# A change to a kernel

A Trainium2 kernel in Tile for eight cores. Each change is traced through the code before it is run; then its result is given, and at the end why.

## The inputs

From the reference program:

~~~python
D_MODEL = 1024
BATCH = 1
SEQ = 256
DEPTH = 2
POOL_WINDOWS = (2, 4, 8, 16)
N_POOL_GROUPS = 4
POOL_GROUP_DIM = 64
POOL_WIDTH = N_POOL_GROUPS * POOL_GROUP_DIM
DIFF_HEADS = 6
DIFF_HEAD_DIM = 64
DIFF_V_DIM = 2 * DIFF_HEAD_DIM
DIFF_QK = 2 * DIFF_HEADS * DIFF_HEAD_DIM
DIFF_WIDTH = DIFF_HEADS * DIFF_V_DIM
DIFF_QBLOCK = 128
CONV_CH = 256
CONV_WIDTH = 31
MOBA_HEADS = 6
MOBA_HEAD_DIM = 128
MOBA_WIDTH = MOBA_HEADS * MOBA_HEAD_DIM
MOBA_BLOCK = 256
MOBA_TOPK = 3
MOBA_QCHUNK = 16
MIX_WIDTH = POOL_WIDTH + DIFF_WIDTH
AB_IN = POOL_WIDTH + 2 * DIFF_QK + DIFF_WIDTH
CD_IN = 2 * CONV_CH + 3 * MOBA_WIDTH
D_FF = -(-8 * D_MODEL // (3 * 256)) * 256
N_AB = (DEPTH + 1) // 2
N_CD = DEPTH // 2
EPS = 1e-6
NEG = -1e30
kernel_name = "hybrid_pool_diffattn_conformer_moba_trunk"
_drawn_inputs = setup_float32
def setup_float32(seed: int = 0) -> dict:
    key = jax.random.key(0)
    ks = jax.random.split(key, 20)
    f32 = jnp.float32
    def nrm(k, shape, s):
        return jax.random.normal(k, shape, f32) * s
    return {
        "x": nrm(ks[0], (BATCH, SEQ, D_MODEL), 1.0),
        "norm_mix_g": 1.0 + nrm(ks[1], (DEPTH, D_MODEL), 0.02),
        "norm_ffn_g": 1.0 + nrm(ks[2], (DEPTH, D_MODEL), 0.02),
        "norm_final_g": 1.0 + nrm(ks[3], (D_MODEL,), 0.02),
        "ab_w_in": nrm(ks[4], (N_AB, D_MODEL, AB_IN), D_MODEL ** -0.5),
        "ab_w_out": nrm(ks[5], (N_AB, MIX_WIDTH, D_MODEL), MIX_WIDTH ** -0.5),
        "pool_w": nrm(ks[6], (N_AB, N_POOL_GROUPS, POOL_GROUP_DIM, POOL_GROUP_DIM), POOL_GROUP_DIM ** -0.5),
        "pool_scale": 1.0 + nrm(ks[7], (N_AB, POOL_WIDTH), 0.02),
        "diff_lambda": nrm(ks[8], (N_AB, 4, DIFF_HEAD_DIM), 0.1),
        "diff_subln_g": 1.0 + nrm(ks[9], (N_AB, DIFF_V_DIM), 0.02),
        "cd_w_in": nrm(ks[10], (N_CD, D_MODEL, CD_IN), D_MODEL ** -0.5),
        "cd_w_out": nrm(ks[11], (N_CD, MIX_WIDTH, D_MODEL), MIX_WIDTH ** -0.5),
        "conv_w": nrm(ks[12], (N_CD, CONV_WIDTH, CONV_CH), CONV_WIDTH ** -0.5),
        "conv_b": nrm(ks[13], (N_CD, CONV_CH), 0.02),
        "conv_ln_g": 1.0 + nrm(ks[14], (N_CD, CONV_CH), 0.02),
        "conv_ln_b": nrm(ks[15], (N_CD, CONV_CH), 0.02),
        "ffn_w_gate": nrm(ks[16], (DEPTH, D_MODEL, D_FF), D_MODEL ** -0.5),
        "ffn_w_up": nrm(ks[17], (DEPTH, D_MODEL, D_FF), D_MODEL ** -0.5),
        "ffn_w_down": nrm(ks[18], (DEPTH, D_FF, D_MODEL), D_FF ** -0.5),
    }
def setup_float32(seed=0):
    import zlib
    import numpy as np
    out = dict(_drawn_inputs(seed))
    spreads = {}
    factors = {'norm_ffn_g': 3.253,
     'norm_final_g': 3.013,
     'pool_scale': 7.182,
     'diff_subln_g': 3.933,
     'conv_b': 5.781,
     'conv_ln_g': 8.0,
     'conv_ln_b': 8.0}
    for name, (base, spread) in spreads.items():
        noise = np.random.default_rng([zlib.crc32(name.encode()), seed]).standard_normal(out[name].shape)
        drawn = base * np.exp(spread * noise) if base else spread * noise
        out[name] = __import__('jax').numpy.asarray(drawn.astype(out[name].dtype))
    for name, factor in factors.items():
        out[name] = (out[name] * factor).astype(out[name].dtype)
    return out
def setup_inputs():
    return {k: jnp.asarray(v).astype(jnp.bfloat16) for k, v in setup_float32(0).items()}
~~~

## The kernel

This version passes the check below.

~~~python
import numpy as np
import ml_dtypes
import concourse.bass as bass
from concourse import mybir
AF = mybir.ActivationFunctionType
ALU = mybir.AluOpType
AX = mybir.AxisListType
BF = mybir.dt.bfloat16
F32 = mybir.dt.float32
ALL = ("core_a", "core_b", "hbm")
EPS = 1e-6
WINDOWS = (2, 4, 8, 16)
def input_shard_spec():
    return {
        "ab_w_out": (None, None, ALL),
        "cd_w_out": (None, None, ALL),
        "ffn_w_gate": (None, None, ALL),
        "ffn_w_up": (None, None, ALL),
        "ffn_w_down": (None, ALL, None),
    }
def _bf(a):
    return np.ascontiguousarray(a.astype(ml_dtypes.bfloat16))
def _consts():
    i = np.arange(128)
    ident = np.eye(128, dtype=np.float32)
    mask = np.where(i[None, :] <= i[:, None], 0.0, -1e30).astype(np.float32)
    c1 = _bf(np.concatenate([ident, mask], axis=1))
    bands = []
    s, t = i[:, None], i[None, :]
    for w in WINDOWS:
        inside = ((t - s) >= 0) & ((t - s) < w)
        first = np.where(inside, 1.0 / np.minimum(t + 1, w), 0.0) - ident
        own = np.where(inside, 1.0 / w, 0.0) - ident
        prev = np.where((t + 128 - s) < w, 1.0 / w, 0.0)
        bands += [first, own, prev]
    cband = _bf(np.concatenate(bands, axis=1))
    wide = np.zeros((128, 15 * 128), np.float32)
    wide[:, 7 * 128:8 * 128] = ident
    sel = np.zeros((128, 8, 128), np.float32)
    for p in range(128):
        for c in range(8):
            sel[p, c, (p % 16) * 8 + c] = 1.0
    same = (i[:, None] // 8 == i[None, :] // 8).astype(np.float32)
    spread = (np.arange(8)[:, None] == (i[None, :] % 8)).astype(np.float32)
    return dict(c1=c1, cband=cband, wide=_bf(wide), sel=_bf(sel.reshape(128, 1024)),
                same=np.ascontiguousarray(same), spread=_bf(spread))
def kernel(tc, ins, outs):
    nc = tc.nc
    groups = [list(range(8))]
    pid = nc.partition_id()
    cst = {k: nc.inline_tensor(v, name="cst_" + k) for k, v in _consts().items()}
    x = ins["x"][0]
    out = outs[0][0]
    from contextlib import ExitStack
    with ExitStack() as es:
        pool = es.enter_context(tc.sbuf_pool(name="sbuf", bufs=1))
        wk = es.enter_context(tc.sbuf_pool(name="work", bufs=2))
        pa = es.enter_context(tc.psum_pool(name="pacc", bufs=4))
        pt = es.enter_context(tc.psum_pool(name="ptr", bufs=2))
        ps = es.enter_context(tc.psum_pool(name="pst", bufs=2))
        names = ["y0", "h0", "r0", "n0", "y1", "h1"]
        land = {(n, X): pool.tile([128, 8, 128], BF, name=f"l_{n}_{X}") for n in names for X in (0, 1)}
        for X in (0, 1):
            land["r1", X] = pool.tile([128, 1024], BF, name=f"l_r1_{X}")
            land["o", X] = pool.tile([128, 8, 128], BF, name=f"l_o_{X}")
        xt = [pool.tile([128, 1024], BF, name=f"x{X}") for X in (0, 1)]
        for X in (0, 1):
            nc.sync.dma_start(out=xt[X][:], in_=x[X * 128:(X + 1) * 128, :])
        keys = [(n, X) for n in names + ["r1", "o"] for X in (0, 1)]
        with tc.collective(replica_groups=groups, shared_outs=[land[k][:] for k in keys], sems=len(keys)) as cc:
            sem = dict(zip(keys, cc.sems))
            def prog(role):
                _role(nc, tc, cc, sem, land, pool, wk, pa, pt, ps, ins, cst, xt, x, out, pid, role)
            with tc.If(pid == 0) as c0:
                prog(0)
            with c0.Else():
                with tc.If(pid == 1) as c1:
                    prog(1)
                with c1.Else():
                    prog(2)
def _role(nc, tc, cc, sem, land, pool, wk, pa, pt, ps, ins, cst, xt, x, out, pid, role):
    attn = role == 2
    mm = nc.tensor.matmul
    act = nc.scalar.activation
    V = nc.vector
    nc.scalar.preload_act_table_set("natural_log_exp_and_others")
    def sb(shape, dtype, name):
        return pool.tile(shape, dtype, name=f"{name}")
    def tmp(shape, dtype, tag):
        return wk.tile(shape, dtype, name=tag)
    def acc(n=512):
        return pa.tile([128, n], F32, name="acc")
    def tr(n=1024):
        return pt.tile([128, n], BF, name="tr")
    def small(n=512):
        return ps.tile([128, n], F32, name="st")
    c1 = sb([128, 256], BF, "c1")
    nc.scalar.dma_start(out=c1[:], in_=cst["c1"][:, :])
    ident, mask = c1[:, 0:128], c1[:, 128:256]
    nv = 33 if attn else 103
    vr = sb([128, 128], BF, "vr")
    nc.scalar.dma_start(out=vr[0:16, :], in_=ins["norm_mix_g"][:, :].rearrange("a (k p) -> (a k) p", p=128))
    nc.scalar.dma_start(out=vr[16:32, :], in_=ins["norm_ffn_g"][:, :].rearrange("a (k p) -> (a k) p", p=128))
    nc.scalar.dma_start(out=vr[32:33, :], in_=ins["diff_subln_g"][:, :])
    if not attn:
        for r0, n in ((33, "pool_scale"), (35, "conv_b"), (37, "conv_ln_g"), (39, "conv_ln_b")):
            nc.scalar.dma_start(out=vr[r0:r0 + 2, :], in_=ins[n][:, :].rearrange("a (k p) -> (a k) p", p=128))
        nc.scalar.dma_start(out=vr[41:103, :], in_=ins["conv_w"][0].rearrange("a (k p) -> (a k) p", p=128))
    def wload(eng, name, src, k=8):
        f = src.shape[1]
        t = sb([128, k, f], BF, name)
        eng.dma_start(out=t[:], in_=src.rearrange("(k p) f -> p k f", p=128))
        return t
    w0, w1 = ins["ab_w_in"][0], ins["cd_w_in"][0]
    if attn:
        win0 = sb([128, 8, 384], BF, "win0")
        for j, base in enumerate((256 - 256, 256 + 768 - 256, 256 + 1536 - 256)):
            nc.sync.dma_start(
                out=win0[:, :, j * 128:(j + 1) * 128],
                in_=w0[:, bass.ds(pid * 128 + base, 128)].rearrange("(k p) f -> p k f", p=128))
    else:
        win0 = wload(nc.sync, "win0", w0[:, role * 128:(role + 1) * 128])
    xc = sb([128, 2, 128], BF, "xc")
    xcol = x[:, bass.ds(pid * 128, 128)] if attn else x[:, role * 128:(role + 1) * 128]
    nc.sync.dma_start(out=xc[:], in_=xcol.rearrange("(k p) f -> p k f", p=128))
    if attn:
        lam_r = sb([128, 256], BF, "lam_r")
        nc.scalar.dma_start(out=lam_r[:], in_=ins["diff_lambda"][:, :, :].rearrange("a b c -> a (b c)").partition_broadcast(128)
                            if False else ins["diff_lambda"][0].flatten().partition_broadcast(128))
    else:
        bands = sb([128, 2, 3, 128], BF, "bands")
        nc.scalar.dma_start(out=bands[:], in_=cst["cband"][:, role * 768:(role + 1) * 768].rearrange("p (g k t) -> p g k t", g=2, k=3))
        pw = sb([128, 128], BF, "pw")
        nc.gpsimd.memset(pw[:], 0.0)
        for g in (0, 1):
            nc.scalar.dma_start(out=pw[g * 64:(g + 1) * 64, g * 64:(g + 1) * 64], in_=ins["pool_w"][0, 2 * role + g])
    wo0 = wload(nc.sync, "wo0", ins["ab_w_out"][0])
    wg, wu, wd = [None, None], [None, None], [None, None]
    def load_ffn(l):
        wg[l] = wload(nc.sync, f"wg{l}", ins["ffn_w_gate"][l])
        wu[l] = wload(nc.sync, f"wu{l}", ins["ffn_w_up"][l])
        d = ins["ffn_w_down"][l]
        t = sb([128, 3, 1024], BF, f"wd{l}")
        nc.sync.dma_start(out=t[:, 0:2, :], in_=d[0:256, :].rearrange("(k p) f -> p k f", p=128))
        nc.sync.dma_start(out=t[0:96, 2, :], in_=d[256:352, :])
        wd[l] = t
    load_ffn(0)
    if attn:
        win1 = sb([128, 8, 384], BF, "win1")
        for j, base in enumerate((512 - 256, 512 + 768 - 256, 512 + 1536 - 256)):
            nc.sync.dma_start(
                out=win1[:, :, j * 128:(j + 1) * 128],
                in_=w1[:, bass.ds(pid * 128 + base, 128)].rearrange("(k p) f -> p k f", p=128))
    else:
        win1 = wload(nc.sync, "win1", w1[:, 0:512])
    wo1 = wload(nc.sync, "wo1", ins["cd_w_out"][0])
    load_ffn(1)
    er = sb([128, 1024], BF, "er")
    wide = cst["wide"]
    nc.sync.dma_start(out=er[:], in_=wide[:, bass.ds(896 - pid * 128, 1024)] if attn else wide[:, 896 - role * 128:1920 - role * 128])
    sel = sb([128, 8, 128], BF, "sel")
    nc.sync.dma_start(out=sel[:], in_=cst["sel"][:, :].rearrange("p (c m) -> p c m", c=8))
    same = sb([128, 128], F32, "same")
    nc.sync.dma_start(out=same[:], in_=cst["same"][:, :])
    spread = sb([8, 128], BF, "spread")
    nc.sync.dma_start(out=spread[:], in_=cst["spread"][:, :])
    g8 = sb([8, 128], BF, "g8")
    nc.sync.dma_start(out=g8[:], in_=ins["norm_final_g"][:].rearrange("(c f) -> c f", f=128))
    ones = sb([128, 128], BF, "ones")
    V.memset(ones[:], 1.0)
    eps = sb([128, 1], F32, "eps")
    V.memset(eps[:], EPS)
    vp = tr()
    nc.tensor.transpose(vp[:, 0:nv], vr[0:nv, :], ident[0:nv, 0:nv])
    vec = sb([128, 104], F32, "vec")
    V.tensor_copy(vec[:, 0:nv], vp[:, 0:nv])
    if attn:
        gsub = sb([128, 1], F32, "gsub")
        V.tensor_scalar(gsub[:], vec[:, 32:33], 0.8, None, op0=ALU.mult)
        lp = sb([128, 2, 64], F32, "lp")
        lr = lam_r[:].rearrange("p (a b c) -> p a b c", a=2, b=2)
        V.tensor_tensor(lp[:], lr[:, :, 0, :], lr[:, :, 1, :], op=ALU.mult)
        ls = sb([128, 2], F32, "ls")
        V.tensor_reduce(ls[:], lp[:], axis=AX.X, op=ALU.add)
        le = sb([128, 2], F32, "le")
        act(le[:], ls[:], AF.Exp)
        nlam = sb([128, 1], F32, "nlam")
        V.scalar_tensor_tensor(nlam[:], le[:, 1:2], -0.2, le[:, 0:1], op0=ALU.add, op1=ALU.subtract)
    def fold(eng, w, col):
        for k in range(8):
            eng.tensor_scalar(w[:, k, :], w[:, k, :], vec[:, col + k:col + k + 1], None, op0=ALU.mult)
    h = [sb([128, 128], F32, f"h{X}") for X in (0, 1)]
    xcp = tr()
    for X in (0, 1):
        nc.tensor.transpose(xcp[:, X * 128:(X + 1) * 128], xc[:, X, :], ident)
    for X in (0, 1):
        V.tensor_copy(h[X][:], xcp[:, X * 128:(X + 1) * 128])
    def send(key, src, **pat):
        inc = cc.remote_dma_broadcast_einops(land[key][:], src, remote_sem=sem[key], **pat)
        cc.wait_inc(sem[key], inc, acquire=[land[key][:]])
    def gather(n, X, src):
        send((n, X), src, repeat="R p f -> S p R f")
    def token_stats(src, want):
        sq = tmp([128, 8, 128], BF, "sq")
        act(sq[:, 0:3, :], src[:, 0:3, :], AF.Square)
        V.tensor_tensor(sq[:, 3:8, :], src[:, 3:8, :], src[:, 3:8, :], op=ALU.mult)
        ss = small()
        for k in range(8):
            mm(ss[:, 0:1], sq[:, k, :], ones[:, 0:1], start=(k == 0), stop=(k == 7))
        return stats_from(ss[:, 0:1], 1.0 / 1024, want)
    def stats_from(ss, scale, want):
        L = tmp([128, 1], F32, "L")
        act(L[:], ss, AF.Ln, bias=eps[:], scale=scale)
        res = []
        for e in want:
            r = tmp([128, 1], F32, f"r{abs(int(e * 2))}")
            act(r[:], L[:], AF.Exp, scale=e)
            res.append(r)
        return res
    kT, vS = [None, None], [None, None]
    qz = [None, None]
    if attn:
        for X in (0, 1):
            qz[X] = sb([128, 2, 128], BF, f"qz{X}")
            V.memset(qz[X][:], 0.0)
    def qkv(X, src, win, rstd, qscale, l):
        p = acc()
        for k in range(8):
            mm(p[:, 0:384], src[:, k, :], win[:, k, :], start=(k == 0), stop=(k == 7))
        q = tmp([128, 256], BF, "qk")
        V.tensor_scalar(q[:], p[:, 0:256], rstd[:], None, op0=ALU.mult)
        v = sb([128, 128], BF, f"v{l}{X}")
        act(v[:], p[:, 256:384], AF.Copy, scale=rstd[:])
        t = tr()
        for j in (0, 1):
            nc.tensor.transpose(t[:, j * 128:(j + 1) * 128], q[:, j * 128:(j + 1) * 128], ident)
        qT = sb([128, 128], BF, f"qT{l}{X}")
        k_ = sb([128, 128], BF, f"kT{l}{X}")
        V.tensor_copy(k_[:], t[:, 128:256])
        kT[X], vS[X] = k_, v
        if l == 1:
            act(qT[:], t[:, 0:128], AF.Copy, scale=qscale)
            return [qT[:]]
        for u in (0, 1):
            rows = slice(u * 64, (u + 1) * 64)
            act(qz[X][rows, u, :], t[rows, 0:128], AF.Copy, scale=qscale)
        return [qz[X][:, u, :] for u in (0, 1)]
    def softmax(X, qT, subs):
        nk = 128 * (X + 1)
        s = acc()
        sv = s[:, 0:subs * nk].rearrange("p (s k) -> p s k", s=subs)
        for u in range(subs):
            for kt in range(X + 1):
                o = sv[:, u, kt * 128:(kt + 1) * 128]
                mm(o, qT[u], kT[kt][:], start=True, stop=(kt != X))
                if kt == X:
                    mm(o, ident, mask, start=False, stop=True)
        nm = tmp([128, subs], F32, f"nm{subs}")
        V.tensor_reduce(nm[:], sv, axis=AX.X, op=ALU.max, negate=True)
        P = tmp([128, subs, nk], BF, f"P{subs}{X}")
        sm = tmp([128, subs], F32, f"sm{subs}")
        for u in range(subs):
            act(P[:, u, :], sv[:, u, :], AF.Exp, bias=nm[:, u:u + 1], accum_out=sm[:, u:u + 1])
        ri = tmp([128, subs], F32, f"ri{subs}")
        V.reciprocal(ri[:], sm[:])
        return P, ri
    def transposed(a, n, tag):
        t = tr()
        for j in range(n):
            nc.tensor.transpose(t[:, j * 128:(j + 1) * 128], a[:, j * 128:(j + 1) * 128], ident)
        o = tmp([128, n, 128], BF, tag)
        V.tensor_copy(o[:].rearrange("p a b -> p (a b)"), t[:, 0:n * 128])
        return o
    xT = [None, None]
    def l0_pre(X):
        sq = tmp([128, 1024], BF, "xsq")
        ss = tmp([128, 1], F32, "xss")
        act(sq[:], xt[X][:], AF.Square, accum_out=ss[:])
        (r,) = stats_from(ss[:], 1.0 / 1024, [-0.5])
        t = tr()
        for k in range(8):
            nc.tensor.transpose(t[:, k * 128:(k + 1) * 128], xt[X][:, k * 128:(k + 1) * 128], ident)
        xT[X] = sb([128, 8, 128], BF, f"xT{X}")
        V.tensor_tensor(xT[X][:], t[:].rearrange("p (k t) -> p k t", k=8),
                        vec[:, 0:8].unsqueeze(2).to_broadcast([128, 8, 128]), op=ALU.mult)
        return r
    def l0_attn(X):
        r = l0_pre(X)
        qT = qkv(X, xT[X], win0, r, 0.125, 0)
        P, ri = softmax(X, qT, 2)
        nk = 128 * (X + 1)
        r1 = tmp([128, 1], F32, "r1n")
        V.tensor_tensor(r1[:], ri[:, 1:2], nlam[:], op=ALU.mult)
        t1 = tmp([128, nk], BF, f"t1{X}")
        V.tensor_scalar(t1[:], P[:, 1, :], r1[:], None, op0=ALU.mult)
        a = tmp([128, nk], BF, f"a{X}")
        V.scalar_tensor_tensor(a[:], P[:, 0, :], ri[:, 0:1], t1[:], op0=ALU.mult, op1=ALU.add)
        aT = transposed(a, X + 1, f"aT{X}")
        o = small()
        for kt in range(X + 1):
            mm(o[:, 0:128], aT[:, kt, :], vS[kt][:], start=(kt == 0), stop=(kt == X))
        sq = tmp([128, 128], BF, "osq")
        ss = tmp([128, 1], F32, "oss")
        act(sq[:], o[:, 0:128], AF.Square, accum_out=ss[:])
        (rr,) = stats_from(ss[:], 1.0 / 128, [-0.5])
        y = tmp([128, 128], BF, "y")
        V.tensor_scalar(y[:], o[:, 0:128], rr[:], None, op0=ALU.mult)
        t = tr()
        nc.tensor.transpose(t[:, 0:128], y[:], ident)
        yT = sb([128, 128], BF, f"yT0{X}")
        V.tensor_scalar(yT[:], t[:, 0:128], gsub[:], None, op0=ALU.mult)
        gather("y0", X, yT[:])
    uS = [None, None]
    def l0_pool(X):
        r = l0_pre(X)
        p = acc()
        for k in range(8):
            mm(p[:, 0:128], xT[X][:, k, :], win0[:, k, :], start=(k == 0), stop=(k == 7))
        u = sb([128, 128], BF, f"u{X}")
        V.tensor_scalar(u[:], p[:, 0:128], r[:], None, op0=ALU.mult)
        uS[X] = u
        dT = small()
        for g in (0, 1):
            cols = slice(g * 64, (g + 1) * 64)
            if X == 0:
                mm(dT[cols, 0:128], uS[0][:, cols], bands[:, g, 0, :], start=True, stop=True)
            else:
                mm(dT[cols, 0:128], uS[0][:, cols], bands[:, g, 2, :], start=True, stop=False)
                mm(dT[cols, 0:128], uS[1][:, cols], bands[:, g, 1, :], start=False, stop=True)
        d = tmp([128, 128], BF, "dT")
        V.tensor_copy(d[:], dT[:, 0:128])
        yp = small()
        mm(yp[:, 0:128], pw[:], d[:], start=True, stop=True)
        yT = sb([128, 128], BF, f"yT0{X}")
        sc = vec[:, 33 + role:34 + role]
        V.tensor_scalar(yT[:], yp[:, 0:128], sc, None, op0=ALU.mult)
        gather("y0", X, yT[:])
    hb = {}
    def out_proj(X, l):
        Y = land[f"y{l}", X]
        p = small()
        w = wo0 if l == 0 else wo1
        for k in range(8):
            if l == 1 and k < 2:
                rhs = Y[:, 0:2, k * 64:(k + 1) * 64]
                o = p[:, 0:128].rearrange("p (a b) -> p a b", a=2)
            else:
                rhs, o = Y[:, k, :], p[:, 0:128]
            mm(o, w[:, k, :], rhs, start=(k == 0), stop=(k == 7))
        hn = sb([128, 128], BF, f"hb{l}{X}")
        V.tensor_tensor(hn[:], p[:, 0:128], h[X][:], op=ALU.add)
        hb[l, X] = hn
        gather(f"h{l}", X, hn[:])
        if l == 0:
            V.tensor_tensor(h[X][:], p[:, 0:128], h[X][:], op=ALU.add)
    def silu_parts(out_, g, nr, r2, u, n, tagp):
        e = tmp([128, n], F32, tagp + "e")
        act(e[:], g, AF.Exp, scale=nr[:])
        gs = tmp([128, n], F32, tagp + "gs")
        V.tensor_scalar(gs[:], g, r2[:], None, op0=ALU.mult)
        gu = tmp([128, n], F32, tagp + "gu")
        V.tensor_tensor(gu[:], u, gs[:], op=ALU.mult)
        div(out_, gu[:], e[:], tagp, n)
    def div(out_, num, e, tagp, n):
        e1 = tmp([128, n], F32, tagp + "e1")
        V.tensor_scalar(e1[:], e, 1.0, None, op0=ALU.add)
        rc = tmp([128, n], F32, tagp + "rc")
        V.reciprocal(rc[:], e1[:])
        V.tensor_tensor(out_, num, rc[:], op=ALU.mult)
    def ffn(X, l):
        H = land[f"h{l}", X]
        r, r2 = token_stats(H, [-0.5, -1.0])
        nr = tmp([128, 1], F32, "nr")
        V.tensor_scalar(nr[:], r[:], -1.0, None, op0=ALU.mult)
        g, u = acc(), acc()
        for k in range(8):
            mm(g[:, 0:352], H[:, k, :], wg[l][:, k, :], start=(k == 0), stop=(k == 7))
        for k in range(8):
            mm(u[:, 0:352], H[:, k, :], wu[l][:, k, :], start=(k == 0), stop=(k == 7))
        a = tmp([128, 352], BF, "fa")
        silu_parts(a[:], g[:, 0:352], nr, r2, u[:, 0:352], 352, "f")
        t = tr()
        for j in (0, 1):
            nc.tensor.transpose(t[:, j * 128:(j + 1) * 128], a[:, j * 128:(j + 1) * 128], ident)
        nc.tensor.transpose(t[0:96, 256:384], a[:, 256:352], ident)
        aT = tmp([128, 3, 128], BF, "faT")
        V.tensor_copy(aT[:, 0:2, :].rearrange("p a b -> p (a b)"), t[:, 0:256])
        V.tensor_copy(aT[0:96, 2, :], t[0:96, 256:384])
        kk = [128, 128, 96]
        part = sb([128, 8, 128], BF, f"part{l}{X}")
        if l == 0:
            for half in (0, 1):
                p = acc()
                for dt in range(4):
                    c = (half * 4 + dt) * 128
                    for j in range(3):
                        mm(p[:, dt * 128:(dt + 1) * 128], wd[l][0:kk[j], j, c:c + 128], aT[0:kk[j], j, :],
                           start=(j == 0), stop=(j == 2))
                dst = part[:, half * 4:half * 4 + 4, :].rearrange("p a b -> p (a b)")
                if half == 0:
                    act(dst, p[:], AF.Copy)
                else:
                    V.tensor_copy(dst, p[:])
            send(("r0", X), part[:], rearrange="R p S f -> S p R f")
        else:
            pf = part[:].rearrange("p a b -> p (a b)")
            for half in (0, 1):
                p = acc()
                c = slice(half * 512, half * 512 + 512)
                mm(p[:], hb[1, X][:], er[:, c], start=True, stop=False)
                for j in range(3):
                    mm(p[:], aT[0:kk[j], j, :], wd[l][0:kk[j], j, c], start=False, stop=(j == 2))
                if half == 0:
                    act(pf[:, c], p[:], AF.Copy)
                else:
                    V.tensor_copy(pf[:, c], p[:])
            send(("r1", X), pf, rearrange="R (S t) f -> S (R t) f")
    def reduce0(X):
        R = land["r0", X]
        p = small()
        for k in range(8):
            mm(p[:, 0:128], ident, R[:, k, :], start=(k == 0), stop=(k == 7))
        hn = sb([128, 128], BF, f"hn{X}")
        V.tensor_tensor(hn[:], p[:, 0:128], h[X][:], op=ALU.add)
        gather("n0", X, hn[:])
        V.tensor_tensor(h[X][:], p[:, 0:128], h[X][:], op=ALU.add)
    def l1_attn(X):
        H = land["n0", X]
        (r,) = token_stats(H, [-0.5])
        qT = qkv(X, H, win1, r, 128 ** -0.5, 1)
        P, ri = softmax(X, qT, 1)
        nk = 128 * (X + 1)
        a = tmp([128, nk], BF, f"a{X}")
        V.tensor_scalar(a[:], P[:, 0, :], ri[:], None, op0=ALU.mult)
        aT = transposed(a, X + 1, f"aT{X}")
        o = small()
        for kt in range(X + 1):
            mm(o[:, 0:128], vS[kt][:], aT[:, kt, :], start=(kt == 0), stop=(kt == X))
        yT = sb([128, 128], BF, f"yT1{X}")
        V.tensor_copy(yT[:], o[:, 0:128])
        gather("y1", X, yT[:])
    def l1_conv(X):
        t0 = X * 128 + role * 64
        lo = max(t0 - 30, 0)
        n, pad = t0 + 64 - lo, 30 - (t0 - lo)
        segs = []
        pos = lo
        while pos < t0 + 64:
            hx = pos // 128
            end = min((hx + 1) * 128, t0 + 64)
            segs.append((hx, pos - hx * 128, end - pos, pos - lo))
            pos = end
        sq = tmp([128, 8, 94], BF, "csq")
        ss = small()
        pr = [acc(), acc()]
        for hx, s, m, o in segs:
            H = land["n0", hx]
            V.tensor_tensor(sq[:, :, o:o + m], H[:, :, s:s + m], H[:, :, s:s + m], op=ALU.mult)
            for k in range(8):
                mm(ss[:, o:o + m], ones[:], sq[:, k, o:o + m], start=(k == 0), stop=(k == 7))
            for c in range(4):
                for k in range(8):
                    mm(pr[c // 2][:, (c % 2) * 94 + o:(c % 2) * 94 + o + m], win1[:, k, c * 128:(c + 1) * 128],
                       H[:, k, s:s + m], start=(k == 0), stop=(k == 7))
        L = tmp([128, 94], F32, "cL")
        act(L[:, 0:n], ss[:, 0:n], AF.Ln, bias=eps[:], scale=1.0 / 1024)
        R = tmp([128, 94], F32, "cR")
        act(R[:, 0:n], L[:, 0:n], AF.Exp, scale=-0.5)
        Rb = R[:, 0:n].unsqueeze(1).to_broadcast([128, 2, n])
        uv = pr[0][:, 0:188].rearrange("p (c t) -> p c t", c=2)[:, :, 0:n]
        bv = pr[1][:, 0:188].rearrange("p (c t) -> p c t", c=2)[:, :, 0:n]
        br = tmp([128, 2, 94], F32, "cbr")
        V.tensor_tensor(br[:, :, 0:n], bv, Rb, op=ALU.mult)
        e = tmp([128, 2, 94], F32, "ce")
        act(e[:, :, 0:n], br[:, :, 0:n], AF.Exp, scale=-1.0)
        ur = tmp([128, 2, 94], F32, "cur")
        V.tensor_tensor(ur[:, :, 0:n], uv, Rb, op=ALU.mult)
        e1 = tmp([128, 2, 94], F32, "ce1")
        V.tensor_scalar(e1[:, :, 0:n], e[:, :, 0:n], 1.0, None, op0=ALU.add)
        rc = tmp([128, 2, 94], F32, "crc")
        V.reciprocal(rc[:, :, 0:n], e1[:, :, 0:n])
        hg = tmp([128, 2, 94], BF, "chg")
        if pad:
            V.memset(hg[:, :, 0:pad], 0.0)
        V.tensor_tensor(hg[:, :, pad:94], ur[:, :, 0:n], rc[:, :, 0:n], op=ALU.mult)
        cp = acc()
        for c in (0, 1):
            for j in range(31):
                mm(cp[:, c * 64:(c + 1) * 64], diag[:, j, c, :], hg[:, c, j:j + 64], start=(j == 0), stop=(j == 30))
        cf = tmp([128, 2, 64], F32, "cf")
        cb = tmp([128, 2, 64], BF, "cb")
        for c in (0, 1):
            act(cf[:, c, :], cp[:, c * 64:(c + 1) * 64], AF.Identity, bias=vec[:, 35 + c:36 + c])
            V.tensor_scalar(cb[:, c, :], cp[:, c * 64:(c + 1) * 64], vec[:, 35 + c:36 + c], None, op0=ALU.add)
        mu = small()
        for c in (0, 1):
            mm(mu[:, 0:64], on256[:], cb[:, c, :], start=(c == 0), stop=(c == 1))
        d = tmp([128, 2, 64], F32, "cd")
        V.tensor_tensor(d[:], cf[:], mu[:, 0:64].unsqueeze(1).to_broadcast([128, 2, 64]), op=ALU.subtract)
        dq = tmp([128, 2, 64], BF, "cdq")
        act(dq[:], d[:], AF.Square)
        va = small()
        for c in (0, 1):
            mm(va[:, 0:64], on256[:], dq[:, c, :], start=(c == 0), stop=(c == 1))
        L2 = tmp([128, 64], F32, "cL2")
        act(L2[:], va[:, 0:64], AF.Ln, bias=eps[:])
        rs = tmp([128, 64], F32, "crs")
        act(rs[:], L2[:], AF.Exp, scale=-0.5)
        z = tmp([128, 2, 64], F32, "cz")
        V.tensor_tensor(z[:], d[:], rs[:].unsqueeze(1).to_broadcast([128, 2, 64]), op=ALU.mult)
        zz = tmp([128, 2, 64], F32, "czz")
        for c in (0, 1):
            V.tensor_scalar(zz[:, c, :], z[:, c, :], vec[:, 37 + c:38 + c], vec[:, 39 + c:40 + c], op0=ALU.mult, op1=ALU.add)
        ez = tmp([128, 2, 64], F32, "cez")
        act(ez[:], zz[:], AF.Exp, scale=-1.0)
        yT = sb([128, 128], BF, f"yT1{X}")
        fl = lambda t: t[:].rearrange("p a b -> p (a b)")
        div(yT[:], fl(zz), fl(ez), "cz", 128)
        gather("y1", X, yT[:])
    def final(X):
        R = land["r1", X]
        p = small()
        for c in range(8):
            mm(p[:, 0:128], sel[:, c, :], R[:, c * 128:(c + 1) * 128], start=(c == 0), stop=(c == 7))
        sq = tmp([128, 128], F32, "zsq")
        ss = tmp([128, 1], F32, "zss")
        act(sq[:], p[:, 0:128], AF.Square, accum_out=ss[:])
        tot = small()
        mm(tot[:, 0:1], same[:], ss[:], start=True, stop=True)
        (r,) = stats_from(tot[:, 0:1], 1.0 / 1024, [-0.5])
        o = sb([128, 128], BF, f"o{X}")
        V.scalar_tensor_tensor(o[:], p[:, 0:128], r[:], gf[:], op0=ALU.mult, op1=ALU.mult)
        gather("o", X, o[:])
        if role == 0:
            dst = out[X * 128:(X + 1) * 128, :].rearrange("(R t) (c f) -> (t c) R f", R=8, f=128) if False else \
                out[X * 128:(X + 1) * 128, :].flatten().rearrange("(R p f) -> p R f", R=8, p=128)
            nc.sync.dma_start(out=dst, in_=land["o", X][:])
    mixer0 = l0_attn if attn else l0_pool
    mixer1 = l1_attn if attn else l1_conv
    mixer0(0)
    mixer0(1)
    fold(nc.gpsimd, wg[0], 16)
    fold(V, wu[0], 16)
    out_proj(0, 0)
    out_proj(1, 0)
    if not attn:
        diag = sb([128, 31, 2, 128], BF, "diag")
        for j in range(31):
            for c in (0, 1):
                V.tensor_scalar(diag[:, j, c, :], ident, vec[:, 41 + 2 * j + c:42 + 2 * j + c], None, op0=ALU.mult)
        on256 = sb([128, 128], BF, "on256")
        V.memset(on256[:], 1.0 / 256)
    ffn(0, 0)
    fold(V, win1, 8)
    fold(nc.gpsimd, wg[1], 24)
    fold(nc.gpsimd, wu[1], 24)
    ffn(1, 0)
    gp = small()
    mm(gp[:, 0:128], spread[:], g8[:], start=True, stop=True)
    gf = sb([128, 128], F32, "gf")
    V.tensor_copy(gf[:], gp[:, 0:128])
    reduce0(0)
    reduce0(1)
    mixer1(0)
    mixer1(1)
    out_proj(0, 1)
    out_proj(1, 1)
    ffn(0, 1)
    ffn(1, 1)
    final(0)
    final(1)
~~~

## The check

Each version is built for the chip and then run in the instruction-level simulator with its race detector on. The run must end, and the outputs must be finite and agree with the reference within bounds. A version can fail by a data race, a semaphore race, a deadlock, NaN or inf, wrong values, a read of memory that it has not written, or a refusal by the build. The simulator fills memory that was never written with NaN and refuses most reads of bytes that still belong to an earlier tile. Tile gives a tile its slot at its first write; tiles of one tag take their slots in the order in which the code first writes them, while other ready work may be reordered; a deadlock over slots is found when the kernel is built.

## Change 1, to the kernel above

~~~diff
--- before.py
+++ after.py
@@ -66,7 +66,10 @@
         xt = [pool.tile([128, 1024], BF, name=f"x{X}") for X in (0, 1)]
         for X in (0, 1):
             nc.sync.dma_start(out=xt[X][:], in_=x[X * 128:(X + 1) * 128, :])
-        keys = [(n, X) for n in names + ["r1", "o"] for X in (0, 1)]
+        for n in ("h0", "n0", "h1"):
+            for X in (0, 1):
+                land[n + "s", X] = pool.tile([128, 8, 2], BF, name=f"l_{n}s_{X}")
+        keys = list(land)
         with tc.collective(replica_groups=groups, shared_outs=[land[k][:] for k in keys], sems=len(keys)) as cc:
             sem = dict(zip(keys, cc.sems))
             def prog(role):
@@ -83,7 +86,7 @@
     mm = nc.tensor.matmul
     act = nc.scalar.activation
     V = nc.vector
-    nc.scalar.preload_act_table_set("natural_log_exp_and_others")
+    nc.scalar.preload_act_table_set("exp_and_others")
     def sb(shape, dtype, name):
         return pool.tile(shape, dtype, name=f"{name}")
     def tmp(shape, dtype, tag):
@@ -97,27 +100,36 @@
     c1 = sb([128, 256], BF, "c1")
     nc.scalar.dma_start(out=c1[:], in_=cst["c1"][:, :])
     ident, mask = c1[:, 0:128], c1[:, 128:256]
-    nv = 33 if attn else 103
+    nv = 12 if attn else 82
     vr = sb([128, 128], BF, "vr")
-    nc.scalar.dma_start(out=vr[0:16, :], in_=ins["norm_mix_g"][:, :].rearrange("a (k p) -> (a k) p", p=128))
-    nc.scalar.dma_start(out=vr[16:32, :], in_=ins["norm_ffn_g"][:, :].rearrange("a (k p) -> (a k) p", p=128))
-    nc.scalar.dma_start(out=vr[32:33, :], in_=ins["diff_subln_g"][:, :])
+    def own(src):
+        return src[:, bass.ds(pid * 128, 128)] if attn else src[:, role * 128:(role + 1) * 128]
+    nc.scalar.dma_start(out=vr[0:8, :], in_=ins["norm_mix_g"][0].rearrange("(k p) -> k p", p=128))
+    nc.scalar.dma_start(out=vr[8:9, :], in_=own(ins["norm_ffn_g"][0:1, :]))
+    nc.scalar.dma_start(out=vr[9:10, :], in_=own(ins["norm_mix_g"][1:2, :]))
+    nc.scalar.dma_start(out=vr[10:11, :], in_=own(ins["norm_ffn_g"][1:2, :]))
+    nc.scalar.dma_start(out=vr[11:12, :], in_=ins["diff_subln_g"][:, :])
     if not attn:
-        for r0, n in ((33, "pool_scale"), (35, "conv_b"), (37, "conv_ln_g"), (39, "conv_ln_b")):
+        for r0, n in ((12, "pool_scale"), (14, "conv_b"), (16, "conv_ln_g"), (18, "conv_ln_b")):
             nc.scalar.dma_start(out=vr[r0:r0 + 2, :], in_=ins[n][:, :].rearrange("a (k p) -> (a k) p", p=128))
-        nc.scalar.dma_start(out=vr[41:103, :], in_=ins["conv_w"][0].rearrange("a (k p) -> (a k) p", p=128))
+        nc.scalar.dma_start(out=vr[20:82, :], in_=ins["conv_w"][0].rearrange("a (k p) -> (a k) p", p=128))
     def wload(eng, name, src, k=8):
         f = src.shape[1]
         t = sb([128, k, f], BF, name)
-        eng.dma_start(out=t[:], in_=src.rearrange("(k p) f -> p k f", p=128))
+        for k0 in range(0, k, 4):
+            eng.dma_start(out=t[:, k0:k0 + 4, :], in_=src[k0 * 128:(k0 + 4) * 128, :].rearrange("(k p) f -> p k f", p=128))
         return t
     w0, w1 = ins["ab_w_in"][0], ins["cd_w_in"][0]
+    def load_qkv(name, w, base):
+        t = sb([128, 8, 384], BF, name)
+        v = w[:, base:base + 2304].rearrange("(k p) (j c) -> p k j c", p=128, j=3)
+        for k in range(0, 8, 2):
+            for j in range(3):
+                nc.sync.dma_start(out=t[:, k:k + 2, j * 128:(j + 1) * 128],
+                                  in_=w[k * 128:(k + 2) * 128, bass.ds(pid * 128 + (base + j * 768 - 256), 128)].rearrange("(k p) f -> p k f", p=128))
+        return t
     if attn:
-        win0 = sb([128, 8, 384], BF, "win0")
-        for j, base in enumerate((256 - 256, 256 + 768 - 256, 256 + 1536 - 256)):
-            nc.sync.dma_start(
-                out=win0[:, :, j * 128:(j + 1) * 128],
-                in_=w0[:, bass.ds(pid * 128 + base, 128)].rearrange("(k p) f -> p k f", p=128))
+        win0 = load_qkv("win0", w0, 256)
     else:
         win0 = wload(nc.sync, "win0", w0[:, role * 128:(role + 1) * 128])
     xc = sb([128, 2, 128], BF, "xc")
@@ -141,16 +153,13 @@
         wu[l] = wload(nc.sync, f"wu{l}", ins["ffn_w_up"][l])
         d = ins["ffn_w_down"][l]
         t = sb([128, 3, 1024], BF, f"wd{l}")
-        nc.sync.dma_start(out=t[:, 0:2, :], in_=d[0:256, :].rearrange("(k p) f -> p k f", p=128))
+        for k0 in (0, 1):
+            nc.sync.dma_start(out=t[:, k0, :], in_=d[k0 * 128:(k0 + 1) * 128, :])
         nc.sync.dma_start(out=t[0:96, 2, :], in_=d[256:352, :])
         wd[l] = t
     load_ffn(0)
     if attn:
-        win1 = sb([128, 8, 384], BF, "win1")
-        for j, base in enumerate((512 - 256, 512 + 768 - 256, 512 + 1536 - 256)):
-            nc.sync.dma_start(
-                out=win1[:, :, j * 128:(j + 1) * 128],
-                in_=w1[:, bass.ds(pid * 128 + base, 128)].rearrange("(k p) f -> p k f", p=128))
+        win1 = load_qkv("win1", w1, 512)
     else:
         win1 = wload(nc.sync, "win1", w1[:, 0:512])
     wo1 = wload(nc.sync, "wo1", ins["cd_w_out"][0])
@@ -172,11 +181,11 @@
     V.memset(eps[:], EPS)
     vp = tr()
     nc.tensor.transpose(vp[:, 0:nv], vr[0:nv, :], ident[0:nv, 0:nv])
-    vec = sb([128, 104], F32, "vec")
+    vec = sb([128, 84], F32, "vec")
     V.tensor_copy(vec[:, 0:nv], vp[:, 0:nv])
     if attn:
         gsub = sb([128, 1], F32, "gsub")
-        V.tensor_scalar(gsub[:], vec[:, 32:33], 0.8, None, op0=ALU.mult)
+        V.tensor_scalar(gsub[:], vec[:, 11:12], 0.8, None, op0=ALU.mult)
         lp = sb([128, 2, 64], F32, "lp")
         lr = lam_r[:].rearrange("p (a b c) -> p a b c", a=2, b=2)
         V.tensor_tensor(lp[:], lr[:, :, 0, :], lr[:, :, 1, :], op=ALU.mult)
@@ -186,9 +195,6 @@
         act(le[:], ls[:], AF.Exp)
         nlam = sb([128, 1], F32, "nlam")
         V.scalar_tensor_tensor(nlam[:], le[:, 1:2], -0.2, le[:, 0:1], op0=ALU.add, op1=ALU.subtract)
-    def fold(eng, w, col):
-        for k in range(8):
-            eng.tensor_scalar(w[:, k, :], w[:, k, :], vec[:, col + k:col + k + 1], None, op0=ALU.mult)
     h = [sb([128, 128], F32, f"h{X}") for X in (0, 1)]
     xcp = tr()
     for X in (0, 1):
@@ -200,23 +206,37 @@
         cc.wait_inc(sem[key], inc, acquire=[land[key][:]])
     def gather(n, X, src):
         send((n, X), src, repeat="R p f -> S p R f")
-    def token_stats(src, want):
-        sq = tmp([128, 8, 128], BF, "sq")
-        act(sq[:, 0:3, :], src[:, 0:3, :], AF.Square)
-        V.tensor_tensor(sq[:, 3:8, :], src[:, 3:8, :], src[:, 3:8, :], op=ALU.mult)
+    mhalf = sb([128, 1], F32, "mhalf")
+    V.memset(mhalf[:], -0.5)
+    def rsqrt(ss, scale, tag):
+        m = tmp([128, 1], F32, tag + "m")
+        V.tensor_scalar(m[:], ss, scale, EPS, op0=ALU.mult, op1=ALU.add)
+        r = tmp([128, 1], F32, tag + "r")
+        nc.gpsimd.tensor_tensor(r[:], m[:], mhalf[:], op=ALU.pow)
+        return r
+    hgp = {}
+    def prescale(X, col):
+        t = sb([128, 128], F32, f"hgp{col}{X}")
+        V.tensor_scalar(t[:], h[X][:], vec[:, col:col + 1], None, op0=ALU.mult)
+        hgp[X] = t
+    def publish(n, X, p, col):
+        hn = sb([128, 128], F32, f"h_{n}{X}")
+        V.tensor_tensor(hn[:], p, h[X][:], op=ALU.add)
+        hg = sb([128, 128], BF, f"hg_{n}{X}")
+        V.scalar_tensor_tensor(hg[:], p, vec[:, col:col + 1], hgp[X][:], op0=ALU.mult, op1=ALU.add)
+        gather(n, X, hg[:])
+        sq = tmp([128, 128], BF, "sq")
+        act(sq[:], hn[:], AF.Square)
         ss = small()
-        for k in range(8):
-            mm(ss[:, 0:1], sq[:, k, :], ones[:, 0:1], start=(k == 0), stop=(k == 7))
-        return stats_from(ss[:, 0:1], 1.0 / 1024, want)
-    def stats_from(ss, scale, want):
-        L = tmp([128, 1], F32, "L")
-        act(L[:], ss, AF.Ln, bias=eps[:], scale=scale)
-        res = []
-        for e in want:
-            r = tmp([128, 1], F32, f"r{abs(int(e * 2))}")
-            act(r[:], L[:], AF.Exp, scale=e)
-            res.append(r)
-        return res
+        mm(ss[:, 0:1], sq[:], ones[:, 0:1], start=True, stop=True)
+        st = sb([128, 1], F32, f"st_{n}{X}")
+        V.tensor_copy(st[:], ss[:, 0:1])
+        gather(n + "s", X, st[:].bitcast(BF))
+        h[X] = hn
+    def token_rstd(n, X):
+        ss = tmp([128, 1], F32, "tss")
+        V.tensor_reduce(ss[:], land[n + "s", X][:].rearrange("p r b -> p (r b)").bitcast(F32), axis=AX.X, op=ALU.add)
+        return rsqrt(ss[:], 1.0 / 1024, "t")
     kT, vS = [None, None], [None, None]
     qz = [None, None]
     if attn:
@@ -276,7 +296,7 @@
         sq = tmp([128, 1024], BF, "xsq")
         ss = tmp([128, 1], F32, "xss")
         act(sq[:], xt[X][:], AF.Square, accum_out=ss[:])
-        (r,) = stats_from(ss[:], 1.0 / 1024, [-0.5])
+        r = rsqrt(ss[:], 1.0 / 1024, "x")
         t = tr()
         for k in range(8):
             nc.tensor.transpose(t[:, k * 128:(k + 1) * 128], xt[X][:, k * 128:(k + 1) * 128], ident)
@@ -302,7 +322,7 @@
         sq = tmp([128, 128], BF, "osq")
         ss = tmp([128, 1], F32, "oss")
         act(sq[:], o[:, 0:128], AF.Square, accum_out=ss[:])
-        (rr,) = stats_from(ss[:], 1.0 / 128, [-0.5])
+        rr = rsqrt(ss[:], 1.0 / 128, "o")
         y = tmp([128, 128], BF, "y")
         V.tensor_scalar(y[:], o[:, 0:128], rr[:], None, op0=ALU.mult)
         t = tr()
@@ -332,7 +352,7 @@
         yp = small()
         mm(yp[:, 0:128], pw[:], d[:], start=True, stop=True)
         yT = sb([128, 128], BF, f"yT0{X}")
-        sc = vec[:, 33 + role:34 + role]
+        sc = vec[:, 12 + role:13 + role]
         V.tensor_scalar(yT[:], yp[:, 0:128], sc, None, op0=ALU.mult)
         gather("y0", X, yT[:])
     hb = {}
@@ -347,38 +367,32 @@
             else:
                 rhs, o = Y[:, k, :], p[:, 0:128]
             mm(o, w[:, k, :], rhs, start=(k == 0), stop=(k == 7))
-        hn = sb([128, 128], BF, f"hb{l}{X}")
-        V.tensor_tensor(hn[:], p[:, 0:128], h[X][:], op=ALU.add)
-        hb[l, X] = hn
-        gather(f"h{l}", X, hn[:])
+        publish(f"h{l}", X, p[:, 0:128], 8 if l == 0 else 10)
         if l == 0:
-            V.tensor_tensor(h[X][:], p[:, 0:128], h[X][:], op=ALU.add)
-    def silu_parts(out_, g, nr, r2, u, n, tagp):
-        e = tmp([128, n], F32, tagp + "e")
-        act(e[:], g, AF.Exp, scale=nr[:])
-        gs = tmp([128, n], F32, tagp + "gs")
-        V.tensor_scalar(gs[:], g, r2[:], None, op0=ALU.mult)
-        gu = tmp([128, n], F32, tagp + "gu")
-        V.tensor_tensor(gu[:], u, gs[:], op=ALU.mult)
-        div(out_, gu[:], e[:], tagp, n)
-    def div(out_, num, e, tagp, n):
-        e1 = tmp([128, n], F32, tagp + "e1")
-        V.tensor_scalar(e1[:], e, 1.0, None, op0=ALU.add)
-        rc = tmp([128, n], F32, tagp + "rc")
-        V.reciprocal(rc[:], e1[:])
-        V.tensor_tensor(out_, num, rc[:], op=ALU.mult)
+            prescale(X, 9)
+        else:
+            hb[X] = sb([128, 128], BF, f"hb{X}")
+            act(hb[X][:], h[X][:], AF.Copy)
     def ffn(X, l):
         H = land[f"h{l}", X]
-        r, r2 = token_stats(H, [-0.5, -1.0])
-        nr = tmp([128, 1], F32, "nr")
-        V.tensor_scalar(nr[:], r[:], -1.0, None, op0=ALU.mult)
+        r = token_rstd(f"h{l}", X)
+        rh = tmp([128, 1], F32, "rh")
+        V.tensor_scalar(rh[:], r[:], 0.5, None, op0=ALU.mult)
+        r2 = tmp([128, 1], F32, "r2")
+        V.tensor_tensor(r2[:], r[:], rh[:], op=ALU.mult)
         g, u = acc(), acc()
         for k in range(8):
             mm(g[:, 0:352], H[:, k, :], wg[l][:, k, :], start=(k == 0), stop=(k == 7))
         for k in range(8):
             mm(u[:, 0:352], H[:, k, :], wu[l][:, k, :], start=(k == 0), stop=(k == 7))
         a = tmp([128, 352], BF, "fa")
-        silu_parts(a[:], g[:, 0:352], nr, r2, u[:, 0:352], 352, "f")
+        th = tmp([128, 352], BF, "fth")
+        act(th[:], g[:, 0:352], AF.Tanh, scale=rh[:])
+        gs = tmp([128, 352], BF, "fgs")
+        V.tensor_scalar(gs[:], g[:, 0:352], r2[:], None, op0=ALU.mult)
+        w = tmp([128, 352], BF, "fw")
+        V.scalar_tensor_tensor(w[:], th[:], 1.0, gs[:], op0=ALU.add, op1=ALU.mult)
+        V.tensor_tensor(a[:], u[:, 0:352], w[:], op=ALU.mult)
         t = tr()
         for j in (0, 1):
             nc.tensor.transpose(t[:, j * 128:(j + 1) * 128], a[:, j * 128:(j + 1) * 128], ident)
@@ -407,7 +421,7 @@
             for half in (0, 1):
                 p = acc()
                 c = slice(half * 512, half * 512 + 512)
-                mm(p[:], hb[1, X][:], er[:, c], start=True, stop=False)
+                mm(p[:], hb[X][:], er[:, c], start=True, stop=False)
                 for j in range(3):
                     mm(p[:], aT[0:kk[j], j, :], wd[l][0:kk[j], j, c], start=False, stop=(j == 2))
                 if half == 0:
@@ -420,13 +434,11 @@
         p = small()
         for k in range(8):
             mm(p[:, 0:128], ident, R[:, k, :], start=(k == 0), stop=(k == 7))
-        hn = sb([128, 128], BF, f"hn{X}")
-        V.tensor_tensor(hn[:], p[:, 0:128], h[X][:], op=ALU.add)
-        gather("n0", X, hn[:])
-        V.tensor_tensor(h[X][:], p[:, 0:128], h[X][:], op=ALU.add)
+        publish("n0", X, p[:, 0:128], 9)
+        prescale(X, 10)
     def l1_attn(X):
         H = land["n0", X]
-        (r,) = token_stats(H, [-0.5])
+        r = token_rstd("n0", X)
         qT = qkv(X, H, win1, r, 128 ** -0.5, 1)
         P, ri = softmax(X, qT, 1)
         nk = 128 * (X + 1)
@@ -450,72 +462,69 @@
             end = min((hx + 1) * 128, t0 + 64)
             segs.append((hx, pos - hx * 128, end - pos, pos - lo))
             pos = end
-        sq = tmp([128, 8, 94], BF, "csq")
-        ss = small()
         pr = [acc(), acc()]
         for hx, s, m, o in segs:
             H = land["n0", hx]
-            V.tensor_tensor(sq[:, :, o:o + m], H[:, :, s:s + m], H[:, :, s:s + m], op=ALU.mult)
-            for k in range(8):
-                mm(ss[:, o:o + m], ones[:], sq[:, k, o:o + m], start=(k == 0), stop=(k == 7))
-            for c in range(4):
+            for c in (2, 3, 0, 1):
                 for k in range(8):
                     mm(pr[c // 2][:, (c % 2) * 94 + o:(c % 2) * 94 + o + m], win1[:, k, c * 128:(c + 1) * 128],
                        H[:, k, s:s + m], start=(k == 0), stop=(k == 7))
-        L = tmp([128, 94], F32, "cL")
-        act(L[:, 0:n], ss[:, 0:n], AF.Ln, bias=eps[:], scale=1.0 / 1024)
-        R = tmp([128, 94], F32, "cR")
-        act(R[:, 0:n], L[:, 0:n], AF.Exp, scale=-0.5)
-        Rb = R[:, 0:n].unsqueeze(1).to_broadcast([128, 2, n])
+        r = token_rstd("n0", X)
+        dr = tmp([128, 128], F32, "cdr")
+        V.tensor_scalar(dr[:], ident, r[:], None, op0=ALU.mult)
+        rp = small()
+        mm(rp[:, 0:128], onesf[:], dr[:], start=True, stop=True)
+        act(Rall[:, X * 128:(X + 1) * 128], rp[:, 0:128], AF.Copy)
+        Rb = Rall[:, lo:lo + n].unsqueeze(1).to_broadcast([128, 2, n])
         uv = pr[0][:, 0:188].rearrange("p (c t) -> p c t", c=2)[:, :, 0:n]
         bv = pr[1][:, 0:188].rearrange("p (c t) -> p c t", c=2)[:, :, 0:n]
         br = tmp([128, 2, 94], F32, "cbr")
         V.tensor_tensor(br[:, :, 0:n], bv, Rb, op=ALU.mult)
         e = tmp([128, 2, 94], F32, "ce")
-        act(e[:, :, 0:n], br[:, :, 0:n], AF.Exp, scale=-1.0)
+        act(e[:, :, 0:n], br[:, :, 0:n], AF.Tanh, scale=0.5)
         ur = tmp([128, 2, 94], F32, "cur")
         V.tensor_tensor(ur[:, :, 0:n], uv, Rb, op=ALU.mult)
-        e1 = tmp([128, 2, 94], F32, "ce1")
-        V.tensor_scalar(e1[:, :, 0:n], e[:, :, 0:n], 1.0, None, op0=ALU.add)
-        rc = tmp([128, 2, 94], F32, "crc")
-        V.reciprocal(rc[:, :, 0:n], e1[:, :, 0:n])
         hg = tmp([128, 2, 94], BF, "chg")
         if pad:
             V.memset(hg[:, :, 0:pad], 0.0)
-        V.tensor_tensor(hg[:, :, pad:94], ur[:, :, 0:n], rc[:, :, 0:n], op=ALU.mult)
+        for c in (0, 1):
+            V.scalar_tensor_tensor(hg[:, c, pad:94], e[:, c, 0:n], 1.0, ur[:, c, 0:n], op0=ALU.add, op1=ALU.mult)
         cp = acc()
         for c in (0, 1):
             for j in range(31):
                 mm(cp[:, c * 64:(c + 1) * 64], diag[:, j, c, :], hg[:, c, j:j + 64], start=(j == 0), stop=(j == 30))
-        cf = tmp([128, 2, 64], F32, "cf")
         cb = tmp([128, 2, 64], BF, "cb")
+        act(cb[:, 0, :], cp[:, 0:64], AF.Identity, bias=vec[:, 14:15])
+        V.tensor_scalar(cb[:, 1, :], cp[:, 64:128], vec[:, 15:16], None, op0=ALU.add)
+        dp = acc()
         for c in (0, 1):
-            act(cf[:, c, :], cp[:, c * 64:(c + 1) * 64], AF.Identity, bias=vec[:, 35 + c:36 + c])
-            V.tensor_scalar(cb[:, c, :], cp[:, c * 64:(c + 1) * 64], vec[:, 35 + c:36 + c], None, op0=ALU.add)
-        mu = small()
-        for c in (0, 1):
-            mm(mu[:, 0:64], on256[:], cb[:, c, :], start=(c == 0), stop=(c == 1))
-        d = tmp([128, 2, 64], F32, "cd")
-        V.tensor_tensor(d[:], cf[:], mu[:, 0:64].unsqueeze(1).to_broadcast([128, 2, 64]), op=ALU.subtract)
+            for c2 in (c, 1 - c):
+                mm(dp[:, c * 64:(c + 1) * 64], centre[:, 0 if c2 == c else 1, :], cb[:, c2, :], start=(c2 == c), stop=(c2 != c))
         dq = tmp([128, 2, 64], BF, "cdq")
-        act(dq[:], d[:], AF.Square)
+        act(dq[:].rearrange("p a b -> p (a b)"), dp[:, 0:128], AF.Square)
         va = small()
         for c in (0, 1):
-            mm(va[:, 0:64], on256[:], dq[:, c, :], start=(c == 0), stop=(c == 1))
-        L2 = tmp([128, 64], F32, "cL2")
-        act(L2[:], va[:, 0:64], AF.Ln, bias=eps[:])
-        rs = tmp([128, 64], F32, "crs")
-        act(rs[:], L2[:], AF.Exp, scale=-0.5)
+            mm(va[0:64, 0:1], dq[:, c, :], ones[:, 0:1], start=(c == 0), stop=(c == 1))
+        vm = tmp([64, 1], F32, "cvm")
+        V.tensor_scalar(vm[:], va[0:64, 0:1], 1.0 / 256, EPS, op0=ALU.mult, op1=ALU.add)
+        rs = tmp([64, 1], F32, "crs")
+        nc.gpsimd.tensor_tensor(rs[:], vm[:], mhalf[0:64, :], op=ALU.pow)
+        ds = tmp([64, 64], F32, "cds")
+        V.tensor_scalar(ds[:], ident[0:64, 0:64], rs[:], None, op0=ALU.mult)
+        rb = small()
+        mm(rb[:, 0:64], onesf[0:64, :], ds[:], start=True, stop=True)
+        rbs = tmp([128, 64], F32, "crbs")
+        act(rbs[:], rb[:, 0:64], AF.Copy)
         z = tmp([128, 2, 64], F32, "cz")
-        V.tensor_tensor(z[:], d[:], rs[:].unsqueeze(1).to_broadcast([128, 2, 64]), op=ALU.mult)
-        zz = tmp([128, 2, 64], F32, "czz")
+        V.tensor_tensor(z[:], dp[:, 0:128].rearrange("p (c t) -> p c t", c=2), rbs[:].unsqueeze(1).to_broadcast([128, 2, 64]), op=ALU.mult)
+        zh = tmp([128, 2, 64], F32, "czh")
         for c in (0, 1):
-            V.tensor_scalar(zz[:, c, :], z[:, c, :], vec[:, 37 + c:38 + c], vec[:, 39 + c:40 + c], op0=ALU.mult, op1=ALU.add)
-        ez = tmp([128, 2, 64], F32, "cez")
-        act(ez[:], zz[:], AF.Exp, scale=-1.0)
+            V.tensor_scalar(zh[:, c, :], z[:, c, :], lnh[:, c:c + 1], lnh[:, 2 + c:3 + c], op0=ALU.mult, op1=ALU.add)
+        tz = tmp([128, 2, 64], F32, "ctz")
+        act(tz[:], zh[:], AF.Tanh)
         yT = sb([128, 128], BF, f"yT1{X}")
         fl = lambda t: t[:].rearrange("p a b -> p (a b)")
-        div(yT[:], fl(zz), fl(ez), "cz", 128)
+        V.scalar_tensor_tensor(yT[:], fl(tz), 1.0, fl(zh), op0=ALU.add, op1=ALU.mult)
         gather("y1", X, yT[:])
     def final(X):
         R = land["r1", X]
@@ -527,7 +536,7 @@
         act(sq[:], p[:, 0:128], AF.Square, accum_out=ss[:])
         tot = small()
         mm(tot[:, 0:1], same[:], ss[:], start=True, stop=True)
-        (r,) = stats_from(tot[:, 0:1], 1.0 / 1024, [-0.5])
+        r = rsqrt(tot[:, 0:1], 1.0 / 1024, "z")
         o = sb([128, 128], BF, f"o{X}")
         V.scalar_tensor_tensor(o[:], p[:, 0:128], r[:], gf[:], op0=ALU.mult, op1=ALU.mult)
         gather("o", X, o[:])
@@ -539,21 +548,26 @@
     mixer1 = l1_attn if attn else l1_conv
     mixer0(0)
     mixer0(1)
-    fold(nc.gpsimd, wg[0], 16)
-    fold(V, wu[0], 16)
+    prescale(0, 8)
+    prescale(1, 8)
     out_proj(0, 0)
     out_proj(1, 0)
     if not attn:
         diag = sb([128, 31, 2, 128], BF, "diag")
+        wh = sb([128, 62], F32, "wh")
+        V.tensor_scalar(wh[:], vec[:, 20:82], 0.5, None, op0=ALU.mult)
         for j in range(31):
             for c in (0, 1):
-                V.tensor_scalar(diag[:, j, c, :], ident, vec[:, 41 + 2 * j + c:42 + 2 * j + c], None, op0=ALU.mult)
-        on256 = sb([128, 128], BF, "on256")
-        V.memset(on256[:], 1.0 / 256)
+                V.tensor_scalar(diag[:, j, c, :], ident, wh[:, 2 * j + c:2 * j + c + 1], None, op0=ALU.mult)
+        centre = sb([128, 2, 128], BF, "centre")
+        V.memset(centre[:, 1, :], -1.0 / 256)
+        V.tensor_scalar(centre[:, 0, :], ident, -1.0 / 256, None, op0=ALU.add)
+        onesf = sb([128, 128], F32, "onesf")
+        V.memset(onesf[:], 1.0)
+        Rall = sb([128, 256], F32, "Rall")
+        lnh = sb([128, 4], F32, "lnh")
+        V.tensor_scalar(lnh[:], vec[:, 16:20], 0.5, None, op0=ALU.mult)
     ffn(0, 0)
-    fold(V, win1, 8)
-    fold(nc.gpsimd, wg[1], 24)
-    fold(nc.gpsimd, wu[1], 24)
     ffn(1, 0)
     gp = small()
     mm(gp[:, 0:128], spread[:], g8[:], start=True, stop=True)
~~~

### Trace

1. The hunks, in order.
- Landing tiles: six new `[128, 8, 2]` BF tiles, `(h0s, n0s, h1s) x X`; `keys = list(land)` goes from 16 to 22 entries, so 22 semaphores.
- The ScalarE table set becomes `exp_and_others`.
- `vr`/`vec` are repacked: `nv` 12 or 82, gamma rows 8, 9, 10 taken from the core's own slice.
- `wload`, `load_qkv` and `wd` loads are split into smaller DMAs.
- `fold` and its five calls go; `prescale`, `publish`, `rsqrt`, `token_rstd` and `mhalf` come in.
- `stats_from`, `token_stats`, `silu_parts` and `div` go; tanh forms replace the last two.
- `out_proj`, `ffn`, `reduce0` and `l1_attn` use the new helpers.
- `l1_conv`: no `csq`; `Rall`, `onesf`, `centre`, `lnh`, `wh` and an extra `acc()` called `dp`.

2. Vector packing. Rows: 0..7 `norm_mix_g[0]`, 8 `norm_ffn_g[0]`, 9 `norm_mix_g[1]`, 10 `norm_ffn_g[1]`, 11 subln, 12-13 `pool_scale`, 14-15 `conv_b`, 16-17 `conv_ln_g`, 18-19 `conv_ln_b`, 20..81 the 62 rows of `conv_w`. 20 + 62 = 82 = `nv`. Readers: `gsub` 11:12, `sc` 12 + role, biases 14:15 and 15:16, `lnh` from 16:20, `wh` from 20:82. The last tap is `wh[:, 61:62]`, inside 62 columns. The transpose reads `vr[0:nv]`, every row loaded, so no NaN enters `vec`.

3. Dynamic slices. `own` takes `pid * 128` of 1024; at pid 7 it ends at 1024. `load_qkv` starts at `pid * 128 + base + j * 768 - 256`; for base 256, j 2, pid 7 it is 2432, ending at 2560 = AB_IN. For base 512 it ends at 2816 = CD_IN. At pid 2, j 0 it starts at 256 or 512, as before. The k trips 0, 2, 4, 6 cover eight slabs for each j. The unused `v` splits 2304 into 3 x 768, which divides. `wload` covers k 0..3 and 4..7; `wd` fills slabs 0 and 1, and rows 0:96 of slab 2. Bounds close.

4. Does gamma still reach every matmul? Old: weight row block k times gamma. New: the publishing core holds features on partitions and sends `p * g + hgp`, where `hgp = h * g`. `prescale(0, 8)` and `prescale(1, 8)` precede `out_proj(., 0)`; `publish` sets `h[X] = hn`, then `prescale(X, 9)` uses the new `h`; `reduce0` publishes with 9, then prescales with 10; `out_proj(., 1)` publishes with 10. Each `hgp[X]` is overwritten only after its use. Names such as `hgp80`, `h_h00` and `hg_h00` do not collide. The residual for the last layer is `hb[X]`, a bf16 copy of unscaled `h[X]`, written before `ffn(X, 1)` reads it. Values agree.

5. Is the statistic still taken from unscaled h? `act(sq[:], hn[:], AF.Square)` uses `hn`, not `hg`. `mm(ss[:, 0:1], sq[:], ones[:, 0:1])` gives one partial sum per token on 128 partitions. `st` is F32 `[128, 1]`, sent as BF `[128, 2]`; the landing tile holds 8 x 2 BF = 8 F32 per partition, read back by `bitcast(F32)` and summed over X. Each source fills its own R slot, so all eight words are written before `acquire` lets the reader in. This closes both unwritten memory and value.

6. Could the second broadcast inside `publish` race or hang? Each `(name, X)` key has its own tile and semaphore and is sent once, so no other increment can meet its wait. All three roles trace the same order of sends: y0, h0, h0s, and so on. If a wait sits in front of the next send, every core has already issued the send being waited for. Pool also carries the pow instructions, but each depends on local data or an earlier gather, never on a later one. No cycle appears in the traced order; the lowering of `wait_inc` and any limit on 22 semaphores lie outside the printed lines. The Trainium skill's big-picture page gives 256 semaphores per NeuronCore, of which some are reserved, above that count.

7. `rsqrt` operands. `ss` may be PSUM (`tot`), but VectorE reads it into `m`; GpSimd sees only `m`, `mhalf` and `r`, all SBUF F32, so the PSUM page's ban on GpSimd access is respected. The base is a non-negative sum times a scale plus 1e-6, so power -0.5 is finite. In conv, `mhalf[0:64, :]` matches `[64, 1]` tiles. Successive pow instructions do not read each other's output.

8. Tanh identities. FFN: `rh = r/2`, `r2 = r*r/2`, so `(1 + tanh(rh g)) * g r2 * u` = silu(gr) times ur. `a` has one PSUM operand, `u`. GLU: `(1 + tanh(b/2)) * u` is twice the gate, and `wh` halves the taps. LN: `zh` is half of zz since all four `lnh` columns are halved; `(1 + tanh(zh)) * zh` is silu(zz). No Ln remains, so Exp and Tanh share the preloaded set, which the activation page lists together.

9. Conv shapes. Role 0, X 0: lo 0, n 64, pad 30. Role 1, X 0: lo 34, n 94, pad 0. Role 0, X 1: lo 98, segments (0, 98, 30, 0) and (1, 0, 64, 30). Role 1, X 1: lo 162, n 94. Is `Rall` written where it is read? For lo 98 columns 98:192 need both halves; `l1_conv(0)` wrote 0:128 and this trip writes 128:256 before the read. `ones^T diag(r)` gives r[t] on every partition. `onesf` and `dr` are both F32, as are `onesf[0:64, :]` and `ds`.

10. `centre` and accumulation. Slab 0 is ident - 1/256, diagonal 255/256, exact in bf16; slab 1 is -1/256. For c 0, c2 runs 0 (start), 1 (stop); for c 1, 1 (start), 0 (stop). The second start clears the bank's bits after the first group is complete, harmless by the PSUM page's rule. `va[0:64, 0:1]` is tokens on partitions, with `scale` 1/256 replacing the old `on256` weight. `cb` is bf16 before centring, a rounding the old mean also saw; the growth in error is small.

11. Slots. Conv needs `pr` twice, `cp` and `dp`: four live at most against `pa` bufs 4. `pr[1]` is first written before `pr[0]`, which merely sets the order. `pr` is finished at `br` and `ur`, before `cp`; the next trip's pair can take those slots, and nothing in X 0 waits on X 1. `publish` holds `p` and `ss`, two of `ps`; `p` is released by `hg`, and `ss` by `st`. `rp`, `va` and `rb` follow one another. `dp` is read by ScalarE and VectorE, which Tile orders within the tensor. The wide F32 FFN temporaries and `csq` disappear, so SBUF shrinks.

12. Removed names. `div`, `fold`, `stats_from`, `token_stats` and `on256` have no remaining call; `eps` is only written. `centre`, `onesf`, `Rall` and `lnh` are set under `if not attn` before `mixer1(0)`.

13. Weighing. No fault follows from the printed lines. The riskiest new access is the bitcast read of `land[n + "s", X]`, closed by `cc.wait_inc(sem[key], inc, acquire=[land[key][:]])` on its own semaphore. What remains is builder behaviour on pow on GpSimd, 4-byte remote rows and 22 collective semaphores. A pass is forecast.

Verdict before the run: it passes the check (chance of passing: 80 in 100).

### Result

The version produced NaN or inf.

~~~text
concourse.bass_interp.WorkerFailure: Worker process crashed during simulation: 4 (exit code 1), 6 (exit code 1)
Worker 4 raised bass_rust.NonfiniteError: st_h00_2481 has 1 nan elements, 0.390625%
(The other workers' errors are in this exception's `raised`, and on stderr.)
~~~

## Why change 1 failed

Another version passed the same check. Against the failing version (the hunks that bear on the fault; one other is left out):

~~~diff
--- before.py
+++ after.py
@@ -68,7 +68,7 @@
             nc.sync.dma_start(out=xt[X][:], in_=x[X * 128:(X + 1) * 128, :])
         for n in ("h0", "n0", "h1"):
             for X in (0, 1):
-                land[n + "s", X] = pool.tile([128, 8, 2], BF, name=f"l_{n}s_{X}")
+                land[n + "s", X] = pool.tile([128, 8, 1], F32, name=f"l_{n}s_{X}")
         keys = list(land)
         with tc.collective(replica_groups=groups, shared_outs=[land[k][:] for k in keys], sems=len(keys)) as cc:
             sem = dict(zip(keys, cc.sems))
@@ -231,11 +229,11 @@
         mm(ss[:, 0:1], sq[:], ones[:, 0:1], start=True, stop=True)
         st = sb([128, 1], F32, f"st_{n}{X}")
         V.tensor_copy(st[:], ss[:, 0:1])
-        gather(n + "s", X, st[:].bitcast(BF))
+        gather(n + "s", X, st[:])
         h[X] = hn
     def token_rstd(n, X):
         ss = tmp([128, 1], F32, "tss")
-        V.tensor_reduce(ss[:], land[n + "s", X][:].rearrange("p r b -> p (r b)").bitcast(F32), axis=AX.X, op=ALU.add)
+        V.tensor_reduce(ss[:], land[n + "s", X][:].rearrange("p r b -> p (r b)"), axis=AX.X, op=ALU.add)
         return rsqrt(ss[:], 1.0 / 1024, "t")
     kT, vS = [None, None], [None, None]
     qz = [None, None]
~~~

`publish` writes `st` as `sb([128, 1], F32, ...)` and sends it with `gather(n + "s", X, st[:].bitcast(BF))`. Each fp32 sum is thereby presented as two bf16 elements. The high half is the sum cut short and stays finite, but the low half is 16 mantissa bits. When its bits 14 to 7 are all ones and its low seven bits are not all zero, it spells a bf16 NaN.

The message names `st_h00` with 1 NaN, 0.390625%, which is 1/256. A `[128, 1]` fp32 tile has 128 elements, but its bf16 view has 256, so the count was taken on that view, which the code takes of `st` only as the broadcast's source. About one arbitrary low half in 256 has this form, and each statistic tile has 128 of them. Workers 4 and 6 crashed; only worker 4's tile is shown. The count of 256 shows that finiteness was judged in the dtype of the access, and the version that sends the same bytes as F32 passes.

The repair makes the landing tile `[128, 8, 1]` F32, sends `st[:]` and reduces without a bitcast. That cures the mistyped view; the bytes carried are the same.

Float32r aside, the skill's DMA page calls for a cast only when source and destination dtypes differ. Both sides were bf16, and `token_rstd` reassembled fp32 before any arithmetic. On a chip the bytes would arrive unchanged, so only the checker objects (not run).

The trace in hindsight. Step 5 quoted the right lines and went wrong at its close: "This closes both unwritten memory and value." It checked that two BF words make one F32 and that eight slots fill, and assumed that a view used only for transport carries no values of its own. It never asked what the low half of an fp32 sum is as a bf16 number. `st` F32 beside `.bitcast(BF)`, with the stated failure on NaN or inf, would have shown 128 arbitrary low halves per send, for six keys on eight cores.

Step 13 picked the bitcast read of the landing tile as riskiest, but rested it on `cc.wait_inc`, which settles order and not element type; the source of the broadcast was not weighed.

Step 6 speaks of a wait in front of the next send. By default `cc.wait_inc` executes nothing and holds no engine: it declares the count, and this core's later accesses of the `acquire` buffer wait for it. That argument was therefore unneeded; its finding of no cycle stands. The trace named no second fault.

To carry over. When a change sends fp32 data through a bf16 `bitcast` under a simulator that rejects NaN, check whether the low halves can spell a bf16 NaN; byte counts and semaphores do not settle that.
